# A change to a kernel

A Trainium2 kernel in Tile. Each change is traced through the code before it is run; then its result is given, and at the end why.

## The inputs

From the reference program:

~~~python
D_MODEL = 2048
BATCH = 1
SEQ = 512
DEPTH = 2
DIFF_HEADS = 8
DIFF_QK_DIM = 64
DIFF_V_DIM = 128
DIFF_WIDTH = DIFF_HEADS * DIFF_V_DIM
MLA_HEADS = 8
MLA_Q_RANK = 512
MLA_KV_RANK = 512
MLA_NOPE_DIM = 128
MLA_ROPE_DIM = 64
MLA_V_DIM = 128
MLA_WIDTH = MLA_HEADS * MLA_V_DIM
MIX_WIDTH = DIFF_WIDTH + MLA_WIDTH
IN_SIZES = (
    DIFF_HEADS * 2 * DIFF_QK_DIM,
    DIFF_HEADS * 2 * DIFF_QK_DIM,
    DIFF_WIDTH,
    DIFF_WIDTH,
    MLA_Q_RANK,
    MLA_KV_RANK,
    MLA_ROPE_DIM,
    MLA_WIDTH,
)
IN_WIDTH = sum(IN_SIZES)
ROPE_THETA = 10000.0
NUM_BUCKETS = 32
MAX_DISTANCE = 128
BLOCK_Q = 128
EPS = 1e-6
NEG_INF = -1e30
kernel_name = "hymba_diffattn_mla_hybrid"
_drawn_inputs = setup_inputs
def setup_inputs(seed: int = 0) -> dict:
    key = jax.random.key(seed)
    ks = jax.random.split(key, 12)
    f32 = jnp.float32
    x = jax.random.normal(ks[0], (BATCH, SEQ, D_MODEL), f32)
    norm_g = 1.0 + 0.02 * jax.random.normal(ks[1], (DEPTH, D_MODEL), f32)
    w_in = jax.random.normal(ks[2], (DEPTH, D_MODEL, IN_WIDTH), f32) * D_MODEL ** -0.5
    diff_lambda = 0.1 * jax.random.normal(ks[3], (DEPTH, 4, DIFF_QK_DIM), f32)
    diff_subln_g = 1.0 + 0.02 * jax.random.normal(ks[4], (DEPTH, DIFF_V_DIM), f32)
    rel_bias_table = 0.2 * jax.random.normal(ks[5], (NUM_BUCKETS, DIFF_HEADS), f32)
    mla_q_norm_g = 1.0 + 0.02 * jax.random.normal(ks[6], (DEPTH, MLA_Q_RANK), f32)
    w_uq = jax.random.normal(ks[7], (DEPTH, MLA_Q_RANK, MLA_HEADS * (MLA_NOPE_DIM + MLA_ROPE_DIM)), f32) * MLA_Q_RANK ** -0.5
    mla_kv_norm_g = 1.0 + 0.02 * jax.random.normal(ks[8], (DEPTH, MLA_KV_RANK), f32)
    w_ukv = jax.random.normal(ks[9], (DEPTH, MLA_KV_RANK, MLA_HEADS * (MLA_NOPE_DIM + MLA_V_DIM)), f32) * MLA_KV_RANK ** -0.5
    w_out = jax.random.normal(ks[10], (DEPTH, MIX_WIDTH, D_MODEL), f32) * MIX_WIDTH ** -0.5
    final_norm_g = 1.0 + 0.02 * jax.random.normal(ks[11], (D_MODEL,), f32)
    return {"x": x, "norm_g": norm_g, "w_in": w_in, "diff_lambda": diff_lambda,
            "diff_subln_g": diff_subln_g, "rel_bias_table": rel_bias_table,
            "mla_q_norm_g": mla_q_norm_g, "w_uq": w_uq, "mla_kv_norm_g": mla_kv_norm_g,
            "w_ukv": w_ukv, "w_out": w_out, "final_norm_g": final_norm_g}
def setup_inputs(seed=0):
    import zlib
    import numpy as np
    out = dict(_drawn_inputs(seed))
    spreads = {}
    factors = {'norm_g': 3.019,
     'diff_lambda': 3.331,
     'diff_subln_g': 6.796,
     'mla_q_norm_g': 8.0,
     'mla_kv_norm_g': 8.0,
     'final_norm_g': 2.905}
    for name, (base, spread) in spreads.items():
        noise = np.random.default_rng([zlib.crc32(name.encode()), seed]).standard_normal(out[name].shape)
        drawn = base * np.exp(spread * noise) if base else spread * noise
        out[name] = __import__('jax').numpy.asarray(drawn.astype(out[name].dtype))
    for name, factor in factors.items():
        out[name] = (out[name] * factor).astype(out[name].dtype)
    return out
~~~

## The kernel

This version passes the check below. Parts that the changes do not touch are left out, as marked.

~~~python
import math
from contextlib import ExitStack
import concourse.bass as bass
import concourse.tile as tile
from concourse import mybir
from concourse.masks import make_identity
from concourse._compat import with_exitstack
F32 = mybir.dt.float32
F32R = mybir.dt.float32r
AF = mybir.ActivationFunctionType
ALU = mybir.AluOpType
AX = mybir.AxisListType
P = 128
T = 512
D = 2048
KC = D // P
DEPTH = 2
EW = 6208
C_Q, C_K, C_V, C_Z = 0, 1024, 2048, 3072
C_CQ, C_CKV, C_KR, C_ZB = 4096, 4608, 5120, 5184
EPS = 1e-6
NH = 8
MLA_SCALE = 192.0 ** -0.5
class WStream:
    def __init__(self, nc, pool, dma_ahead=2, split_ahead=1):
        self.nc, self.pool = nc, pool
        self.descs, self.raw, self.parts = [], {}, {}
        self.nd = self.ns = self.i = 0
        self.da, self.sa = dma_ahead, split_ahead
    def _dma(self, i):
        views, width, _ = self.descs[i]
        r = self.pool.tile([P, 1024], F32, tag="raw", name=f"raw{i}", bufs=2)
        for dst, src in views:
            self.nc.sync.dma_start(out=dst(r), in_=src)
        self.raw[i] = r
    def _split(self, i):
        nc = self.nc
        _, width, kind = self.descs[i]
        r = self.raw.pop(i)
        a = self.pool.tile([P, 1024], F32R, tag="whi", name=f"whi{i}", bufs=2)
        b = self.pool.tile([P, 1024], F32R, tag="wlo", name=f"wlo{i}", bufs=2)
        if kind == "kr":
            for t, k0 in ((a, 0), (b, 8)):
                tv = t.rearrange("p (k s c) -> p k s c", s=2, c=64)
                rv = r.rearrange("p (k c) -> p k c", c=64)[:, k0:k0 + 8, :]
                nc.scalar.copy(out=tv[:, :, 0, :], in_=rv)
                nc.vector.tensor_tensor(out=tv[:, :, 1, :], in0=rv, in1=tv[:, :, 0, :].bitcast(F32), op=ALU.subtract)
        elif kind == "uq":
            rv = r[:, :768].rearrange("p (j c) -> p j c", c=192)
            for o, e, c0, c1 in ((0, 512, 0, 128), (512, 768, 128, 192)):
                av = a[:, o:e].rearrange("p (j c) -> p j c", j=4)
                bv = b[:, o:e].rearrange("p (j c) -> p j c", j=4)
                nc.scalar.copy(out=av, in_=rv[:, :, c0:c1])
                nc.vector.tensor_tensor(out=bv, in0=rv[:, :, c0:c1], in1=av.bitcast(F32), op=ALU.subtract)
        else:
            nc.scalar.copy(out=a[:, :width], in_=r[:, :width])
            nc.vector.tensor_tensor(out=b[:, :width], in0=r[:, :width], in1=a[:, :width].bitcast(F32), op=ALU.subtract)
        self.parts[i] = (a, b)
    def ahead(self):
        while self.nd < min(self.i + self.da, len(self.descs)):
            self._dma(self.nd)
            self.nd += 1
        while self.ns < min(self.i + self.sa, len(self.descs)):
            self._split(self.ns)
            self.ns += 1
    def get(self, ahead=True):
        i = self.i
        self.i += 1
        if ahead:
            self.ahead()
        return self.parts.pop(i)
def run_jobs(ws, jobs, steps):
    done = s = 0
    for _, gen in jobs:
        for _ in gen():
            done += 1
            while s < len(steps) and steps[s][0] <= done:
                steps[s][1]()
                s += 1
    for _, f in steps[s:]:
        f()
@with_exitstack
def trunk(ctx, tc, x, norm_g, w_in, diff_lambda, diff_subln_g, rel_bias_table, mla_q_norm_g,
          w_uq, mla_kv_norm_g, w_ukv, w_out, final_norm_g, onehot, tables, out):
    nc = tc.nc
    x2 = x[0]
    out2 = out[0]
    sb = ctx.enter_context(tc.tile_pool(name="sb", bufs=1))
    psum = ctx.enter_context(tc.tile_pool(name="psum", bufs=1, space=bass.MemoryType.PSUM))
    dram = ctx.enter_context(tc.tile_pool(name="dram", bufs=1, space=bass.MemoryType.DRAM))
# ... lines 91 to 93 left out
    def t_(shape, dt, tag, bufs):
        uid[0] += 1
        return sb.tile(shape, dt, tag=tag, name=f"{tag}_{uid[0]}", bufs=bufs)
    def p_(tag, bufs):
        uid[0] += 1
        return psum.tile([P, T], F32, tag=tag, name=f"p{tag}_{uid[0]}", bufs=bufs)
    def tmp():
        return t_([P, T], F32, "tmp", 4)
    def f32(ap):
        return ap.bitcast(F32)
    ws = WStream(nc, sb)
    def b_half(src2d, c0, r0):
        def dst(r):
            return r.rearrange("p (k c) -> p k c", c=P)
        return ([(dst, src2d[r0:r0 + 1024, c0:c0 + P].rearrange("(k p) c -> p k c", p=P))], 1024, "std")
    def b_kouter(src2d, c0, j):
        def dst(r):
            return r.rearrange("p (k c) -> p k c", c=T)
        return ([(dst, src2d[j * 256:(j + 1) * 256, c0:c0 + T].rearrange("(k p) c -> p k c", p=P))], 1024, "std")
    def b_kr(src2d):
        def dst(r):
            return r.rearrange("p (k c) -> p k c", c=64)
        return ([(dst, src2d[:, C_KR:C_KR + 64].rearrange("(k p) c -> p k c", p=P))], 1024, "kr")
    def b_uq(src2d, j, half):
        def dst(r):
            return r[:, :768].rearrange("p (k c) -> p k c", c=384)
        return ([(dst, src2d[half * 256:(half + 1) * 256, j * 384:(j + 1) * 384].rearrange("(k p) c -> p k c", p=P))], 768, "uq")
    def b_uk(src2d, h):
        def dst(r):
            return r[:, :512].rearrange("p (k c) -> p k c", c=P)
        return ([(dst, src2d[:, h * 256:h * 256 + P].rearrange("(k p) c -> p k c", p=P))], 512, "std")
    def b_uv(src2d, q, j):
        views = []
        for k in range(2):
            def dst(r, k=k):
                return r[:, k * T:(k + 1) * T].rearrange("p (h c) -> p h c", c=P)
            row = (2 * j + k) * P
            views.append((dst, src2d[row:row + P, q * 1024:(q + 1) * 1024].rearrange("p (h c) -> p h c", c=256)[:, :, P:]))
        return (views, 1024, "std")
    ident = sb.tile([P, P], F32, name="ident")
    make_identity(nc, ident)
    ones = sb.tile([P, P], F32R, name="ones")
    ones_f = sb.tile([P, P], F32, name="ones_f")
    nc.vector.memset(ones_f, 1.0)
    nc.vector.tensor_copy(out=ones, in_=ones_f)
    NG = 32 + 16 + 8 + 8 + 2
    graw = t_([NG, P], F32, "graw", 1)
    nc.sync.dma_start(out=graw[0:32, :], in_=norm_g.rearrange("l (k p) -> (l k) p", p=P))
    nc.sync.dma_start(out=graw[32:48, :], in_=final_norm_g.rearrange("(k p) -> k p", p=P))
    nc.sync.dma_start(out=graw[48:56, :], in_=mla_q_norm_g.rearrange("l (k p) -> (l k) p", p=P))
    nc.sync.dma_start(out=graw[56:64, :], in_=mla_kv_norm_g.rearrange("l (k p) -> (l k) p", p=P))
    nc.sync.dma_start(out=graw[64:66, :], in_=diff_subln_g)
    xt = [None] * KC
    def fetch_x(k):
        xt[k] = t_([P, 4, P], F32, "mb", 8)
        nc.scalar.dma_start(out=xt[k], in_=x2[:, k * P:(k + 1) * P].rearrange("(t p) c -> p t c", p=P))
    for k in range(8):
        fetch_x(k)
    gps = p_("acc", 3)
    nc.tensor.transpose(out=gps[:, :NG], in_=graw, identity=ident[:NG, :NG])
    g = sb.tile([P, NG], F32, name="g")
    nc.vector.tensor_copy(out=g, in_=gps[:, :NG])
    def g_norm(l, k):
        return g[:, l * 16 + k:l * 16 + k + 1]
    def g_fin(k):
        return g[:, 32 + k:33 + k]
    def g_q(l, k):
        return g[:, 48 + l * 4 + k:49 + l * 4 + k]
    def g_kv(l, k):
        return g[:, 56 + l * 4 + k:57 + l * 4 + k]
    lam_init = [0.8 - 0.6 * math.exp(-0.3 * l) for l in range(DEPTH)]
    gsub = sb.tile([P, 2], F32, name="gsub")
    for l in range(DEPTH):
        nc.vector.tensor_scalar(out=gsub[:, l:l + 1], in0=g[:, 64 + l:65 + l], scalar1=1.0 - lam_init[l], scalar2=None, op0=ALU.mult)
    xres = dram.tile([DEPTH, KC, P, T], F32, name="xres")
    xh, xl = [None] * KC, [None] * KC
    def split_into(k, src, scale):
        hi = t_([P, T], F32R, f"xh{k}", 1)
        lo = t_([P, T], F32R, f"xl{k}", 1)
        if scale is None:
            nc.scalar.copy(out=hi, in_=src)
            nc.vector.tensor_tensor(out=lo, in0=src, in1=f32(hi), op=ALU.subtract)
        else:
            nc.scalar.activation(out=hi, in_=src, func=AF.Copy, scale=scale)
            nc.vector.scalar_tensor_tensor(out=lo, in0=src, scalar=scale, in1=f32(hi), op0=ALU.mult, op1=ALU.subtract)
        return hi, lo
    def load_x(k):
        ps = p_("tp", 2)
# ... lines 182 to 188 left out
        xh[k], xl[k] = split_into(k, xr, g_norm(0, k))
        square_into(xr, k, KC - 1)
    def rsqrt_of(dst, src, n):
        shape = list(dst.shape)
        u, v = (tmp(), tmp()) if shape == [P, T] else [t_(shape, F32, f"rs{i}", 1) for i in range(2)]
        nc.vector.tensor_scalar(out=u, in0=src, scalar1=1.0 / n, scalar2=EPS, op0=ALU.mult, op1=ALU.add)
        nc.scalar.activation(out=dst, in_=u, func=AF.Ln)
        nc.scalar.activation(out=dst, in_=dst, func=AF.Exp, scale=-0.5)
        nc.vector.scalar_tensor_tensor(out=v, in0=u, scalar=-0.5, in1=dst, op0=ALU.mult, op1=ALU.mult)
        nc.vector.tensor_tensor(out=v, in0=v, in1=dst, op=ALU.mult)
        nc.vector.scalar_tensor_tensor(out=dst, in0=v, scalar=1.5, in1=dst, op0=ALU.add, op1=ALU.mult)
    st = {}
    def square_into(src, i, last):
        sq = tmp() if i else t_([P, T], F32, "gate", 1)
        nc.scalar.activation(out=sq, in_=src, func=AF.Square)
        if i == 0:
            st["sq"] = sq
        else:
            nc.vector.tensor_tensor(out=st["sq"], in0=st["sq"], in1=sq, op=ALU.add)
        if i == last:
            st["sum"] = ones_sum(st["sq"])
    def ones_sum(acc):
        hi = t_([P, T], F32R, "kr", 2)
        lo = t_([P, T], F32R, "kr", 2)
        nc.scalar.copy(out=hi, in_=acc)
        nc.vector.tensor_tensor(out=lo, in0=acc, in1=f32(hi), op=ALU.subtract)
        def mm():
            ps = p_("acc", 3)
            nc.tensor.matmul(ps, ones, hi, start=True, stop=False)
            nc.tensor.matmul(ps, ones, lo, start=False, stop=True)
            return ps
        return mm
    def mm3(acc, wh, wl, rh, rl, first, last):
        nc.tensor.matmul(acc, wh, rh, start=first, stop=False)
        nc.tensor.matmul(acc, wh, rl, start=False, stop=False)
        nc.tensor.matmul(acc, wl, rh, start=False, stop=last)
    def job_proj(src2d, c0, evac):
        ws.descs += [b_half(src2d, c0, 0), b_half(src2d, c0, 1024)]
        def gen():
            acc = p_("acc", 3)
            for half in range(2):
                hi, lo = ws.get()
                for k in range(8):
                    kc = half * 8 + k
                    c = slice(k * P, (k + 1) * P)
                    mm3(acc, hi[:, c], lo[:, c], xh[kc], xl[kc], kc == 0, kc == KC - 1)
                    if kc == KC - 1:
                        evac(acc)
                    if k % 2:
                        yield
        return 8, gen
    def job_kouter(src2d, c0, evac, xload):
        ws.descs += [b_kouter(src2d, c0, j) for j in range(8)]
        def gen():
            accs = [p_("acc", 3), p_("acc", 3), p_("s", 2), p_("s", 2)]
            xload(0)
            xload(1)
            for j in range(8):
                hi, lo = ws.get()
                for kk in range(2):
                    kc = 2 * j + kk
                    if kc + 2 < KC:
                        xload(kc + 2)
                    for i in range(4):
                        c = slice(kk * T + i * P, kk * T + (i + 1) * P)
                        mm3(accs[i], hi[:, c], lo[:, c], xh[kc], xl[kc], kc == 0, kc == KC - 1)
                        if kc == KC - 1:
                            evac(i)(accs[i])
                    yield
        return 16, gen
    def job_kr(src2d, evac):
        ws.descs.append(b_kr(src2d))
        def gen():
            acc = p_("acc", 3)
            ab = ws.get()
            for kc in range(KC):
                w = ab[kc // 8][:, (kc % 8) * P:(kc % 8 + 1) * P]
                nc.tensor.matmul(acc, w, xh[kc], start=kc == 0, stop=False)
                nc.tensor.matmul(acc, w, xl[kc], start=False, stop=kc == KC - 1)
                if kc == KC - 1:
                    evac(acc)
                if kc % 4 == 3:
                    yield
        return 4, gen
    def job_uq(src2d, j, which, evacs, cin, hold):
        ws.descs += [b_uq(src2d, j, 0), b_uq(src2d, j, 1)]
        def gen():
            blocks = [None, None]
            acc = {}
            for half in range(2):
                hi, lo = ws.get()
                for w in which:
                    if half == 0:
                        acc[w] = p_(*hold[w])
                    for k in range(2):
                        kc = half * 2 + k
                        o = {"a": k * 256, "b": k * 256 + P, "r": 512 + k * P}[w]
                        hw, lw = hi[:, o:o + P], lo[:, o:o + P]
                        c = cin[kc]
                        mm3(acc[w], hw, lw, c[:, 0, :], c[:, 1, :], kc == 0, kc == 3)
                    if half == 1:
                        evacs[w](acc[w])
                    yield
        return 2 * len(which), gen
    def job_uk(src2d, h, evac, cin):
        ws.descs.append(b_uk(src2d, h))
        def gen():
            hi, lo = ws.get()
            acc = p_("acc", 3)
            for kc in range(4):
                c = cin[kc]
                w = slice(kc * P, (kc + 1) * P)
                mm3(acc, hi[:, w], lo[:, w], c[:, 0, :], c[:, 1, :], kc == 0, kc == 3)
                if kc == 3:
                    evac(acc)
                if kc % 2:
                    yield
        return 2, gen
    def job_v(blocks, parts, scaled_by):
        ws.descs += blocks
        n = 2 * len(blocks)
        def gen():
            accs = [p_("acc", 3), p_("acc", 3), p_("acc", 3), p_("o", 1)]
            v = t_([P, 2, 4 * T], F32R, "v", 1)
            for j in range(len(blocks)):
                hi, lo = ws.get()
                for kk in range(2):
                    kc = 2 * j + kk
                    xhi, xlo = parts(kc)
                    w = slice(kk * T, (kk + 1) * T)
                    for t in range(4):
                        c = slice(t * P, (t + 1) * P)
                        nc.tensor.matmul(accs[t], xhi[:, c], hi[:, w], start=kc == 0, stop=False)
                        nc.tensor.matmul(accs[t], xhi[:, c], lo[:, w], start=False, stop=False)
                        nc.tensor.matmul(accs[t], xlo[:, c], hi[:, w], start=False, stop=kc == n - 1)
                        if kc == n - 1:
                            vh, vl = v[:, 0, t * T:(t + 1) * T], v[:, 1, t * T:(t + 1) * T]
                            if scaled_by is None:
                                nc.scalar.copy(out=vh, in_=accs[t])
                                nc.vector.tensor_tensor(out=vl, in0=accs[t], in1=f32(vh), op=ALU.subtract)
                            else:
                                r = rstd[1][:, t:t + 1]
                                nc.scalar.activation(out=vh, in_=accs[t], func=AF.Copy, scale=r)
                                nc.vector.scalar_tensor_tensor(out=vl, in0=accs[t], scalar=r, in1=f32(vh), op0=ALU.mult, op1=ALU.subtract)
                        if t % 2:
                            yield
            st["v"] = v
        return 2 * n, gen
    def job_out_half(l, d, accs, ms):
        ws.descs.append(b_half(w_out[l], d * P, 1024))
        def gen():
            accs[d] = p_("acc", 3)
            hi, lo = ws.get()
            for k in range(8):
                c = slice(k * P, (k + 1) * P)
                mm3(accs[d], hi[:, c], lo[:, c], *ms[k], k == 0, False)
                if k % 2:
                    yield
        return 4, gen
    def job_out_rest(l, d, accs, ms, evac):
        ws.descs.append(b_half(w_out[l], d * P, 0))
        def gen():
            hi, lo = ws.get()
            for k in range(8):
                c = slice(k * P, (k + 1) * P)
                mm3(accs[d], hi[:, c], lo[:, c], *ms[8 + k], False, k == 7)
                if k == 7:
                    evac(accs[d])
                if k % 2:
                    yield
        return 4, gen
    def job_out_pair(l, accs, ms, evac):
        ws.descs += [b_half(w_out[l], d * P, 0) for d in range(2)]
        def gen():
            ws_ = [ws.get(), None]
            for d in range(2):
                if d:
                    ws_[1] = ws.get(False)
                for k in range(7):
                    c = slice(k * P, (k + 1) * P)
                    mm3(accs[d], ws_[d][0][:, c], ws_[d][1][:, c], *ms[8 + k], False, False)
                    if k % 2 or k == 6:
                        yield
            for d in range(2):
                c = slice(7 * P, 8 * P)
                mm3(accs[d], ws_[d][0][:, c], ws_[d][1][:, c], *ms[15], False, True)
                evac(d)(accs[d])
            ws.ahead()
            yield
        return 9, gen
    rstd = [None, None]
    def scaled(acc, dst):
        nc.vector.tensor_tensor(out=dst, in0=acc, in1=rstd[0], op=ALU.mult)
    def split2(dst, src):
        nc.scalar.copy(out=dst[:, 0, :], in_=src)
        nc.vector.tensor_tensor(out=dst[:, 1, :], in0=src, in1=f32(dst[:, 0, :]), op=ALU.subtract)
    def evac_c(lst):
        def f(acc):
            ct = t_([P, T], F32, "ma", 8)
            scaled(acc, ct)
            i = len(lst)
            lst.append(ct)
            square_into(ct, i, 3)
        return f
    def finish_c(lst, dst, gfun):
        def f():
            ps = st["sum"]()
            rc = tmp()
            rsqrt_of(rc, ps, 512)
            for i in range(4):
                cn = tmp()
                nc.vector.scalar_tensor_tensor(out=cn, in0=lst[i], scalar=gfun(i), in1=rc, op0=ALU.mult, op1=ALU.mult)
                c = t_([P, 2, T], F32R, "mb", 8)
                split2(c, cn)
                dst.append(c)
        return f
    def rope_shift(src, n):
        rot = tmp()
        for b in range(0, n, 64):
            nc.scalar.activation(out=rot[b:b + 32, :], in_=src[b + 32:b + 64, :], func=AF.Copy, scale=-1.0)
            nc.scalar.copy(out=rot[b + 32:b + 64, :], in_=src[b:b + 32, :])
        return rot
    def rope(src, n):
        rot = rope_shift(src, n)
        a = tmp()
        nc.vector.tensor_tensor(out=a[:n], in0=src[:n], in1=st["cos"][:n], op=ALU.mult)
        nc.vector.tensor_tensor(out=rot[:n], in0=rot[:n], in1=st["sin"][:n], op=ALU.mult)
        nc.vector.tensor_tensor(out=a[:n], in0=a[:n], in1=rot[:n], op=ALU.add)
        return a
    def evac_kr(acc):
        b = tmp()
        nc.scalar.copy(out=b[0:64, :], in_=acc[64:128, :])
# ... lines 421 to 426 left out
        nc.scalar.copy(out=kb[0:64, :], in_=r[0:64, :])
        nc.scalar.copy(out=ka[64:128, :], in_=r[0:64, :])
        nc.vector.tensor_tensor(out=ka[0:64, :], in0=r[0:64, :], in1=f32(kb[0:64, :]), op=ALU.subtract)
        nc.vector.tensor_tensor(out=kb[64:128, :], in0=r[0:64, :], in1=f32(kb[0:64, :]), op=ALU.subtract)
        st["kr"] = (ka, kb)
    def evac_qr(acc):
        r = rope(acc, P)
        qa = t_([P, T], F32R, "sb", 2)
        qb = t_([P, T], F32R, "sb", 2)
        nc.scalar.copy(out=qa[0:64, :], in_=r[0:64, :])
        nc.scalar.copy(out=qb[64:128, :], in_=r[64:128, :])
        nc.vector.tensor_tensor(out=qa[64:128, :], in0=r[0:64, :], in1=f32(qa[0:64, :]), op=ALU.subtract)
        nc.vector.tensor_tensor(out=qb[0:64, :], in0=r[64:128, :], in1=f32(qb[64:128, :]), op=ALU.subtract)
        st["qr"] = (qa, qb)
    def evac_qn(acc):
        q = t_([P, 2, T], F32R, "qa", 1)
        split2(q, acc)
        st["q"] = q
    def evac_kn(acc):
        k = t_([P, 3, T], F32R, "ka", 1)
        split2(k, acc)
        st["k"] = k
# ... lines 449 to 461 left out
    def evac_dq(acc):
        q = tmp()
        scaled(acc, q)
        s = t_([P, 2, T], F32R, "qa", 1)
        nc.scalar.copy(out=s[0:64, 0, :], in_=q[0:64, :])
        nc.scalar.copy(out=s[64:128, 1, :], in_=q[64:128, :])
        nc.vector.tensor_tensor(out=s[64:128, 0, :], in0=q[0:64, :], in1=f32(s[0:64, 0, :]), op=ALU.subtract)
        nc.vector.tensor_tensor(out=s[0:64, 1, :], in0=q[64:128, :], in1=f32(s[64:128, 1, :]), op=ALU.subtract)
        st["q"] = s
# ... lines 471 to 474 left out
        nc.scalar.copy(out=s[:, 2, :], in_=k)
        nc.scalar.copy(out=s[64:128, 0, :], in_=k[0:64, :])
        nc.scalar.copy(out=s[0:64, 1, :], in_=k[64:128, :])
# ... lines 478 to 480 left out
    PTW = 13 * P
    def softmax(ps, n, bias, scale, tag):
        s = t_([P, T], F32, tag, 2)
        m = t_([P, 2], F32, "m", 8)
        nc.vector.tensor_tensor_reduce(out=s[:, :n], in0=ps[:, :n], in1=bias, scale=-scale, scalar=3.0e38,
                                       op0=ALU.add, op1=ALU.min, accum_out=m[:, 0:1])
        nc.scalar.activation(out=s[:, :n], in_=s[:, :n], func=AF.Exp, scale=-1.0, bias=m[:, 0:1], accum_out=m[:, 1:2])
        nc.vector.reciprocal(out=m[:, 1:2], in_=m[:, 1:2])
        return s, m
    def transpose_w(h, qb, w):
        ps = p_("tp", 2)
        for kb in range(qb + 1):
            nc.tensor.transpose(out=ps[:, kb * P:(kb + 1) * P], in_=w[:, kb * P:(kb + 1) * P], identity=ident)
        n = (qb + 1) * P
        def view(t):
            return t.rearrange("p (b c) -> p b c", c=P)[:, qb:4 * qb + 1:3, :]
        pv = ps[:, :n].rearrange("p (b c) -> p b c", c=P)
        nc.scalar.copy(out=view(h["ph"]), in_=pv)
        nc.vector.tensor_tensor(out=view(h["pl"]), in0=pv, in1=f32(view(h["ph"])), op=ALU.subtract)
    def av(h, kb):
        if kb == 0:
            h["o"] = p_("o", 1)
# ... lines 503 to 509 left out
    def new_pt(h):
        h["ph"] = t_([P, PTW], F32R, "pth", 1)
        h["pl"] = t_([P, PTW], F32R, "ptl", 1)
    def mla_steps(hd, done):
        parity = hd % 2
        h = {"e": hd % 4}
        def s_step(qb):
            def f():
                if qb == 0:
                    h.update(q=st["q"], k=st["k"], qr=st["qr"][parity])
                n = (qb + 1) * P
                c = slice(qb * P, (qb + 1) * P)
                ps = p_("s", 2)
                q, k, qr, (ka, kb) = h["q"], h["k"], h["qr"], st["kr"]
                mm3(ps[:, :n], q[:, 0, c], q[:, 1, c], k[:, 0, :n], k[:, 1, :n], True, False)
                if parity == 0:
                    nc.tensor.matmul(ps[:, :n], qr[:, c], ka[:, :n], start=False, stop=False)
                    nc.tensor.matmul(ps[:, :n], qr[0:64, c], kb[0:64, :n], start=False, stop=True)
                else:
                    nc.tensor.matmul(ps[:, :n], qr[:, c], kb[:, :n], start=False, stop=False)
                    nc.tensor.matmul(ps[:, :n], qr[64:128, c], ka[64:128, :n], start=False, stop=True)
                s, m = softmax(ps, n, st["mask"][:, 384 - qb * P:], MLA_SCALE, "sa")
                nc.vector.tensor_scalar(out=s[:, :n], in0=s[:, :n], scalar1=m[:, 1:2], scalar2=None, op0=ALU.mult)
                h[qb] = s
            return f
        def t_step(qb):
            def f():
                if qb == 0:
                    new_pt(h)
                transpose_w(h, qb, h.pop(qb))
            return f
        def av_step(kb):
            def f():
                if kb == 0:
                    h["v"] = st["v"]
                av(h, kb)
                if kb == 3:
                    m = t_([P, T], F32, "ma", 8)
                    nc.vector.tensor_tensor(out=m, in0=h["o"], in1=st["gates"].pop(0), op=ALU.mult)
                    done(m)
            return f
        return ([(2.5, s_step(0)), (3.5, s_step(1)), (5, t_step(0)), (5.5, s_step(2)), (7, t_step(1)),
                 (7.5, s_step(3)), (9.5, t_step(2)), (11, t_step(3))],
                [(0.5 + 0.5 * kb, av_step(kb)) for kb in range(4)])
    def diff_steps(l, hd, done):
        h = {"e": hd % 4}
        def s_step(qb):
            def f():
                if qb == 0:
                    h.update(q=st["q"], k=st["k"], b=st["bias"][hd])
                n = (qb + 1) * P
                c = slice(qb * P, (qb + 1) * P)
                p0, p1 = p_("s", 2), p_("s", 2)
                q, k = h["q"], h["k"]
                nc.tensor.matmul(p0[:, :n], q[:, 0, c], k[:, 0, :n], start=True, stop=False)
                nc.tensor.matmul(p1[:, :n], q[:, 1, c], k[:, 1, :n], start=True, stop=False)
                nc.tensor.matmul(p0[:, :n], q[0:64, 0, c], k[0:64, 2, :n], start=False, stop=True)
                nc.tensor.matmul(p1[:, :n], q[64:128, 1, c], k[64:128, 2, :n], start=False, stop=True)
                bias = h["b"][:, 384 - qb * P:]
                s0, m0 = softmax(p0, n, bias, 0.125, "sa")
                s1, m1 = softmax(p1, n, bias, 0.125, "sb")
                nc.vector.tensor_scalar(out=s0[:, :n], in0=s0[:, :n], scalar1=m0[:, 1:2], scalar2=None, op0=ALU.mult)
                nc.vector.tensor_tensor(out=m1[:, 1:2], in0=m1[:, 1:2], in1=nlam[:, l:l + 1], op=ALU.mult)
                nc.vector.scalar_tensor_tensor(out=s1[:, :n], in0=s1[:, :n], scalar=m1[:, 1:2], in1=s0[:, :n], op0=ALU.mult, op1=ALU.add)
                h[qb] = s1
            return f
        def t_step(qb):
            def f():
                if qb == 0:
                    new_pt(h)
                transpose_w(h, qb, h.pop(qb))
            return f
        def av_step(kb):
            def f():
                if kb == 0:
                    h["v"] = st["v"]
                av(h, kb)
                if kb == 3:
                    sq = tmp()
                    nc.scalar.activation(out=sq, in_=h["o"], func=AF.Square)
                    h["sum"] = ones_sum(sq)
            return f
        def fin():
            ps = h["sum"]()
            r = tmp()
            rsqrt_of(r, ps, 128)
            nc.vector.scalar_tensor_tensor(out=r, in0=h["o"], scalar=gsub[:, l:l + 1], in1=r, op0=ALU.mult, op1=ALU.mult)
            m = t_([P, T], F32, "mb", 8)
            nc.vector.tensor_tensor(out=m, in0=r, in1=st["gates"].pop(0), op=ALU.mult)
            done(m)
        return ([(3, s_step(0)), (4, s_step(1)), (6, t_step(0)), (7, s_step(2)), (9, t_step(1)),
                 (10, s_step(3)), (13, t_step(2)), (15, t_step(3))],
                [(0.5 + 0.5 * kb, av_step(kb)) for kb in range(4)] + [(5, fin)])
    nlam = sb.tile([P, 2], F32, name="nlam")
    brow = dram.tile([NH, P, 640], F32, name="brow")
    st["bias"] = {}
    def small_setup():
        lp = tmp()
        nc.gpsimd.dma_start(out=lp, in_=bass.AP(tensor=diff_lambda.tensor, offset=diff_lambda.offset, ap=[[0, P], [1, 512]]))
        lv = lp.rearrange("p (l a b c) -> p l a b c", l=2, a=2, b=2)
        pr = tmp()
        prv = pr[:, :256].rearrange("p (l a c) -> p l a c", l=2, a=2)
        for l in range(2):
            nc.vector.tensor_tensor(out=prv[:, l], in0=lv[:, l, :, 0, :], in1=lv[:, l, :, 1, :], op=ALU.mult)
        es = sb.tile([P, 4], F32, name="es")
        nc.vector.reduce_sum(out=es, in_=pr[:, :256].rearrange("p (a c) -> p a c", c=64), axis=AX.X)
        nc.scalar.activation(out=es, in_=es, func=AF.Exp)
        for l in range(2):
            nc.vector.tensor_tensor(out=nlam[:, l:l + 1], in0=es[:, 2 * l + 1:2 * l + 2], in1=es[:, 2 * l:2 * l + 1], op=ALU.subtract)
            nc.vector.tensor_scalar(out=nlam[:, l:l + 1], in0=nlam[:, l:l + 1], scalar1=-lam_init[l], scalar2=None, op0=ALU.add)
        tab = sb.tile([33, NH], F32, name="tab")
        nc.gpsimd.dma_start(out=tab[0:32, :], in_=rel_bias_table)
        nc.vector.tensor_scalar(out=tab[0:32, :], in0=tab[0:32, :], scalar1=8.0, scalar2=None, op0=ALU.mult)
        nc.vector.memset(tab[32:33, :], -8.0e30)
        oh = t_([33, 640], F32, "ptl", 1)
        nc.gpsimd.dma_start(out=oh, in_=onehot)
        tv = t_([NH, 640], F32, "pth", 1)
        for o, n in ((0, 512), (512, 128)):
            ps = p_("acc", 3)
            nc.tensor.matmul(ps[:NH, :n], tab, oh[:, o:o + n], start=True, stop=True)
            nc.vector.tensor_copy(out=tv[:, o:o + n], in_=ps[:NH, :n])
        nc.gpsimd.dma_start(out=brow, in_=bass.AP(tensor=tv.tensor, offset=tv.offset, ap=[list(tv.ap[0]), [0, P], [1, 640]]))
    def load_bias(hd):
        b = t_([P, T], F32, "cs", 3)
        v = brow[hd]
        nc.gpsimd.dma_start(out=b, in_=bass.AP(tensor=v.tensor, offset=v.offset + 127, ap=[[639, P], [1, T]]))
        st["bias"][hd] = b
    def load_tables():
        for i, n in enumerate(("cos", "sin", "mask")):
            st[n] = t_([P, T], F32, "cs", 3)
            nc.gpsimd.dma_start(out=st[n], in_=tables[i])
    def stats_x():
        ps = st["sum"]()
        r = t_([P, T], F32, "rstd", 1)
        rsqrt_of(r, ps, D)
        rstd[0] = r
        r4 = t_([P, 4], F32, "rstd4", 1)
        rsqrt_of(r4, token_sums(), D)
        rstd[1] = r4
    def token_sums():
        ps = p_("acc", 3)
        for t in range(4):
            nc.tensor.matmul(ps[:, t:t + 1], st["sq"][:, t * P:(t + 1) * P], ones_f[:, 0:1], start=t == 0, stop=t == 3)
        return ps[:, 0:4]
    units = []
    def add(jobs, *steps):
        units.append((jobs, sorted((s for ss in steps for s in ss), key=lambda s: s[0])))
    ms = {}
    xnew = {}
    yt = {}
    for l in range(DEPTH):
        wi = w_in[l]
        last = l == DEPTH - 1
        cq, ckv, cqn, ckvn = [], [], [], []
        ecq, eckv = evac_c(cq), evac_c(ckv)
        def z_job(c0, wi=wi):
            return job_proj(wi, c0, evac_z)
        if l == 0:
            add([job_kouter(wi, C_CQ, lambda i, e=ecq: e, load_x)], [(14, stats_x)])
        else:
            add([job_proj(wi, C_CQ + i * P, ecq) for i in range(4)], [(3, stats_x)])
        add([job_proj(wi, C_CKV + i * P, eckv) for i in range(4)],
            [(0.5, load_tables), (4, finish_c(cq, cqn, lambda i, l=l: g_q(l, i)))],
            [(16, small_setup)] if l == 0 else [])
        add([job_kr(wi, evac_kr)], [(2, finish_c(ckv, ckvn, lambda i, l=l: g_kv(l, i)))])
        mix = [None] * 16
        def keep(i, mix=mix):
            def f(m):
                mix[i] = m
            return f
        hold = {"a": ("acc", 3), "r": ("acc", 3), "b": ("acc", 3)}
        ev = {"a": evac_qn, "r": evac_qr, "b": evac_qn}
        def q_job(h, l=l, cqn=cqn):
            return job_uq(w_uq[l], h // 2, ("a", "r") if h % 2 == 0 else ("b",), ev, cqn, hold)
        def k_job(h, l=l, ckvn=ckvn):
            return job_uk(w_ukv[l], h, evac_kn, ckvn)
        def v_mla(q, l=l, ckvn=ckvn):
            return job_v([b_uv(w_ukv[l], q, j) for j in range(2)], lambda kc: (ckvn[kc][:, 0, :], ckvn[kc][:, 1, :]), None)
        def v_diff(q, wi=wi):
            return job_v([b_kouter(wi, C_V + q * T, j) for j in range(8)], lambda kc: (xh[kc], xl[kc]), True)
        def d_jobs(h, wi=wi):
            return [job_proj(wi, C_Q + h * P, evac_dq), job_proj(wi, C_K + h * P, evac_dk)]
        add([q_job(0), k_job(0)])
        tail = []
        for h in range(NH):
            jobs = [z_job(C_ZB + h * P)] + ([v_mla(h // 4)] if h % 4 == 0 else [])
            jobs += [k_job(h + 1), q_job(h + 1)] if h < NH - 1 else d_jobs(0)
            steps, after = mla_steps(h, keep(8 + h))
            add(jobs, tail, steps)
            tail = after
        accs = {}
        mslot = {}
        def split_mix(lo, hi_, mix=mix, ms=mslot):
            def f():
                for i in range(lo, hi_):
                    e = 8 + i if i < 8 else i - 8
                    ms[i] = split_into(i, mix[e], None)
            return f
        def out_evac(d, l=l, last=last):
            def f(acc):
                r = st["res"].pop(d)
                xn = t_([P, T], F32, "ma" if d < 8 or last else "mb", 8)
                nc.vector.tensor_tensor(out=xn, in0=acc, in1=r, op=ALU.add)
                if not last:
                    nc.gpsimd.dma_start(out=xres[l + 1, d], in_=xn)
                square_into(xn, d, -1 if last else KC - 1)
                if last:
                    nc.scalar.activation(out=xn, in_=xn, func=AF.Copy, scale=g_fin(d))
                xnew[d] = xn
            return f
        def load_res(d, l=l):
            def f():
                r = t_([P, T], F32, "cs", 3)
                nc.gpsimd.dma_start(out=r, in_=xres[l, d])
                st.setdefault("res", {})[d] = r
            return f
        for h in range(NH):
            steps, after = diff_steps(l, h, keep(h))
            bias = [(0, lambda h=h: [load_bias(i) for i in ((0, 1) if h == 0 else (h + 1,)) if i < NH])]
            if h < NH - 1:
                add([z_job(C_Z + h * P)] + ([v_diff(h // 4)] if h % 4 == 0 else []) + d_jobs(h + 1), bias, tail, steps)
                tail = after
            else:
                add([z_job(C_Z + h * P), job_out_half(l, 0, accs, mslot), job_out_half(l, 1, accs, mslot)],
                    [(0, load_res(0)), (0, load_res(1)), (5, split_mix(0, 8)), (12, split_mix(8, 15))], tail, steps)
                add([job_out_pair(l, accs, mslot, out_evac)],
                    [(p, f) for p, f in after[:-1]], [(4, after[-1][1]), (4, split_mix(15, 16)), (5, load_res(2))])
        def tail_steps(d):
            def f():
                ps = p_("tp", 2)
                for t in range(4):
                    nc.tensor.transpose(out=ps[:, t * P:(t + 1) * P], in_=xnew[d][:, t * P:(t + 1) * P], identity=ident)
                half, o = divmod(d, 8)
                for t in range(4):
                    if o == 0:
                        yt[t, half] = t_([P, 1024], F32, "mb", 8)
                    eng = nc.scalar.copy if t % 2 else nc.vector.tensor_copy
                    eng(out=yt[t, half][:, o * P:(o + 1) * P], in_=ps[:, t * P:(t + 1) * P])
            return f
        def next_split(l=l):
            for k in range(KC):
                xh[k], xl[k] = split_into(k, xnew[k], g_norm(l + 1, k))
        for d in range(2, KC):
            pre = [(1, load_res(d + 1))] if d + 1 < KC else []
            post = [(2, tail_steps(d - 1))] if last else []
            if last and d == 2:
                post = [(1, tail_steps(0)), (3, tail_steps(1))]
            add([job_out_half(l, d, accs, mslot), job_out_rest(l, d, accs, mslot, out_evac(d))], pre, post)
        if not last:
            add([], [(0, next_split)])
        else:
            add([], [(0, tail_steps(KC - 1))])
    def finish():
        r = sb.tile([P, 4], F32, name="rfin")
        rsqrt_of(r, token_sums(), D)
        for half in range(2):
            for t in range(4):
                y = yt[t, half]
                if t % 2:
                    nc.scalar.activation(out=y, in_=y, func=AF.Copy, scale=r[:, t:t + 1])
                else:
                    nc.vector.tensor_scalar(out=y, in0=y, scalar1=r[:, t:t + 1], scalar2=None, op0=ALU.mult)
                nc.sync.dma_start(out=out2[t * P:(t + 1) * P, half * 1024:(half + 1) * 1024], in_=y)
    ws.ahead()
    for jobs, steps in units:
        run_jobs(ws, jobs, steps)
    finish()
_INS = ['x', 'norm_g', 'w_in', 'diff_lambda', 'diff_subln_g', 'rel_bias_table', 'mla_q_norm_g',
        'w_uq', 'mla_kv_norm_g', 'w_ukv', 'w_out', 'final_norm_g']
_OUTS = [((1, 512, 2048), 'float32')]
def _shape_constants():
    import numpy as np
# ... lines 782 to 791 left out
    inv = f(1.0) / (f(10000.0) ** (np.arange(0, 64, 2, dtype=f) / f(64)))
    ang = np.arange(T, dtype=f)[:, None] * inv[None, :].astype(f)
    ang = np.concatenate([ang, ang, ang, ang], axis=1).T
    mask = np.where(np.arange(T)[None, :] - 384 > np.arange(P)[:, None], f(-1e30), f(0))
    return onehot, np.stack([np.cos(ang), np.sin(ang), mask]).astype(f)
def kernel(**inputs):
# ... lines 798 to 806 left out
    for name, a in given:
        a = _np.ascontiguousarray(a)
        arrays[f"in_{name}_dram"] = a
        args.append(nc.dram_tensor(f"in_{name}_dram", a.shape, _mybir.dt.from_np(a.dtype), kind="ExternalInput").ap())
    for i, (shape, dtype) in enumerate(_OUTS):
        dt = _mybir.dt.from_np(_np.dtype(dtype))
        args.append(nc.dram_tensor(f"out_{i}_dram", shape, dt, kind="ExternalOutput").ap())
# ... lines 814 to 819 left out
~~~

## The check

Each version is built for the chip and then run in the instruction-level simulator with its race detector on. The run must end, and the outputs must be finite and agree with the reference within bounds. A version can fail by a data race, a semaphore race, a deadlock, NaN or inf, wrong values, a read of memory that it has not written, or a refusal by the build. The simulator fills memory that was never written with NaN and refuses most reads of bytes that still belong to an earlier tile. Tile gives a tile its slot at its first write; tiles of one tag take their slots in the order in which the code first writes them, while other ready work may be reordered; a deadlock over slots is found when the kernel is built.

## Change 1, to the kernel above

~~~diff
--- before.py
+++ after.py
@@ -45,13 +45,6 @@
                 rv = r.rearrange("p (k c) -> p k c", c=64)[:, k0:k0 + 8, :]
                 nc.scalar.copy(out=tv[:, :, 0, :], in_=rv)
                 nc.vector.tensor_tensor(out=tv[:, :, 1, :], in0=rv, in1=tv[:, :, 0, :].bitcast(F32), op=ALU.subtract)
-        elif kind == "uq":
-            rv = r[:, :768].rearrange("p (j c) -> p j c", c=192)
-            for o, e, c0, c1 in ((0, 512, 0, 128), (512, 768, 128, 192)):
-                av = a[:, o:e].rearrange("p (j c) -> p j c", j=4)
-                bv = b[:, o:e].rearrange("p (j c) -> p j c", j=4)
-                nc.scalar.copy(out=av, in_=rv[:, :, c0:c1])
-                nc.vector.tensor_tensor(out=bv, in0=rv[:, :, c0:c1], in1=av.bitcast(F32), op=ALU.subtract)
         else:
             nc.scalar.copy(out=a[:, :width], in_=r[:, :width])
             nc.vector.tensor_tensor(out=b[:, :width], in0=r[:, :width], in1=a[:, :width].bitcast(F32), op=ALU.subtract)
@@ -114,14 +107,19 @@
         def dst(r):
             return r.rearrange("p (k c) -> p k c", c=64)
         return ([(dst, src2d[:, C_KR:C_KR + 64].rearrange("(k p) c -> p k c", p=P))], 1024, "kr")
-    def b_uq(src2d, j, half):
-        def dst(r):
-            return r[:, :768].rearrange("p (k c) -> p k c", c=384)
-        return ([(dst, src2d[half * 256:(half + 1) * 256, j * 384:(j + 1) * 384].rearrange("(k p) c -> p k c", p=P))], 768, "uq")
-    def b_uk(src2d, h):
-        def dst(r):
-            return r[:, :512].rearrange("p (k c) -> p k c", c=P)
-        return ([(dst, src2d[:, h * 256:h * 256 + P].rearrange("(k p) c -> p k c", p=P))], 512, "std")
+    def uq_view(src2d, c0, n):
+        return src2d[:, c0:c0 + n].rearrange("(k p) c -> p k c", p=P)
+    def b_uq(src2d, j):
+        def part(o, n):
+            return lambda r: r.rearrange("p (k c) -> p k c", c=256)[:, :, o:o + n]
+        return ([(part(0, 192), uq_view(src2d, j * 384, 192)), (part(192, 64), uq_view(src2d, j * 384 + 320, 64))], 1024, "std")
+    def b_uk(kv2d, h, uq2d=None):
+        def dst(o):
+            return lambda r: r[:, o:o + 512].rearrange("p (k c) -> p k c", c=P)
+        views = [(dst(0), uq_view(kv2d, h * 256, P))]
+        if uq2d is not None:
+            views.append((dst(512), uq_view(uq2d, h * 192, P)))
+        return (views, 512 * len(views), "std")
     def b_uv(src2d, q, j):
         views = []
         for k in range(2):
@@ -222,17 +220,18 @@
         nc.tensor.matmul(acc, wh, rh, start=first, stop=False)
         nc.tensor.matmul(acc, wh, rl, start=False, stop=False)
         nc.tensor.matmul(acc, wl, rh, start=False, stop=last)
-    def job_proj(src2d, c0, evac):
-        ws.descs += [b_half(src2d, c0, 0), b_half(src2d, c0, 1024)]
+    def job_proj(src2d, c0, evac, halves=(0, 1)):
+        ws.descs += [b_half(src2d, c0, half * 1024) for half in halves]
         def gen():
             acc = p_("acc", 3)
-            for half in range(2):
+            for i, half in enumerate(halves):
                 hi, lo = ws.get()
                 for k in range(8):
                     kc = half * 8 + k
                     c = slice(k * P, (k + 1) * P)
-                    mm3(acc, hi[:, c], lo[:, c], xh[kc], xl[kc], kc == 0, kc == KC - 1)
-                    if kc == KC - 1:
+                    end = i == 1 and k == 7
+                    mm3(acc, hi[:, c], lo[:, c], xh[kc], xl[kc], i == 0 and k == 0, end)
+                    if end:
                         evac(acc)
                     if k % 2:
                         yield
@@ -270,40 +269,36 @@
                 if kc % 4 == 3:
                     yield
         return 4, gen
-    def job_uq(src2d, j, which, evacs, cin, hold):
-        ws.descs += [b_uq(src2d, j, 0), b_uq(src2d, j, 1)]
-        def gen():
-            blocks = [None, None]
-            acc = {}
-            for half in range(2):
-                hi, lo = ws.get()
-                for w in which:
-                    if half == 0:
-                        acc[w] = p_(*hold[w])
-                    for k in range(2):
-                        kc = half * 2 + k
-                        o = {"a": k * 256, "b": k * 256 + P, "r": 512 + k * P}[w]
-                        hw, lw = hi[:, o:o + P], lo[:, o:o + P]
-                        c = cin[kc]
-                        mm3(acc[w], hw, lw, c[:, 0, :], c[:, 1, :], kc == 0, kc == 3)
-                    if half == 1:
-                        evacs[w](acc[w])
-                    yield
-        return 2 * len(which), gen
-    def job_uk(src2d, h, evac, cin):
-        ws.descs.append(b_uk(src2d, h))
+    def job_uq(src2d, j, cin):
+        ws.descs.append(b_uq(src2d, j))
         def gen():
             hi, lo = ws.get()
-            acc = p_("acc", 3)
-            for kc in range(4):
-                c = cin[kc]
-                w = slice(kc * P, (kc + 1) * P)
-                mm3(acc, hi[:, w], lo[:, w], c[:, 0, :], c[:, 1, :], kc == 0, kc == 3)
-                if kc == 3:
-                    evac(acc)
-                if kc % 2:
-                    yield
-        return 2, gen
+            for o, evac in ((P, evac_qr), (0, evac_qn)):
+                acc = p_("acc", 3)
+                for kc in range(4):
+                    c = cin[kc]
+                    w = slice(kc * 256 + o, kc * 256 + o + P)
+                    mm3(acc, hi[:, w], lo[:, w], c[:, 0, :], c[:, 1, :], kc == 0, kc == 3)
+                    if kc == 3:
+                        evac(acc)
+                    if kc % 2:
+                        yield
+        return 4, gen
+    def job_uk(kv2d, h, ckv, uq2d=None, cq=None):
+        ws.descs.append(b_uk(kv2d, h, uq2d))
+        def gen():
+            hi, lo = ws.get()
+            for o, evac, cin in ((0, evac_kn, ckv), (512, evac_qn, cq))[:1 if uq2d is None else 2]:
+                acc = p_("acc", 3)
+                for kc in range(4):
+                    c = cin[kc]
+                    w = slice(o + kc * P, o + (kc + 1) * P)
+                    mm3(acc, hi[:, w], lo[:, w], c[:, 0, :], c[:, 1, :], kc == 0, kc == 3)
+                    if kc == 3:
+                        evac(acc)
+                    if kc % 2:
+                        yield
+        return 4, gen
     def job_v(blocks, parts, scaled_by):
         ws.descs += blocks
         n = 2 * len(blocks)
@@ -594,8 +589,9 @@
             r = tmp()
             rsqrt_of(r, ps, 128)
             nc.vector.scalar_tensor_tensor(out=r, in0=h["o"], scalar=gsub[:, l:l + 1], in1=r, op0=ALU.mult, op1=ALU.mult)
-            m = t_([P, T], F32, "mb", 8)
-            nc.vector.tensor_tensor(out=m, in0=r, in1=st["gates"].pop(0), op=ALU.mult)
+            nc.vector.tensor_tensor(out=r, in0=r, in1=st["gates"].pop(0), op=ALU.mult)
+            m = t_([P, 2, T], F32R, "mb", 8)
+            split2(m, r)
             done(m)
         return ([(3, s_step(0)), (4, s_step(1)), (6, t_step(0)), (7, s_step(2)), (9, t_step(1)),
                  (10, s_step(3)), (13, t_step(2)), (15, t_step(3))],
@@ -667,54 +663,53 @@
         if l == 0:
             add([job_kouter(wi, C_CQ, lambda i, e=ecq: e, load_x)], [(14, stats_x)])
         else:
-            add([job_proj(wi, C_CQ + i * P, ecq) for i in range(4)], [(3, stats_x)])
+            add([job_proj(wi, C_CQ + i * P, ecq, (1, 0)) for i in range(4)], [(4.5, stats_x)])
         add([job_proj(wi, C_CKV + i * P, eckv) for i in range(4)],
             [(0.5, load_tables), (4, finish_c(cq, cqn, lambda i, l=l: g_q(l, i)))],
             [(16, small_setup)] if l == 0 else [])
         add([job_kr(wi, evac_kr)], [(2, finish_c(ckv, ckvn, lambda i, l=l: g_kv(l, i)))])
         mix = [None] * 16
-        def keep(i, mix=mix):
+        mslot = {}
+        def keep(i, mix=mix, mslot=mslot):
             def f(m):
                 mix[i] = m
-            return f
-        hold = {"a": ("acc", 3), "r": ("acc", 3), "b": ("acc", 3)}
-        ev = {"a": evac_qn, "r": evac_qr, "b": evac_qn}
-        def q_job(h, l=l, cqn=cqn):
-            return job_uq(w_uq[l], h // 2, ("a", "r") if h % 2 == 0 else ("b",), ev, cqn, hold)
-        def k_job(h, l=l, ckvn=ckvn):
-            return job_uk(w_ukv[l], h, evac_kn, ckvn)
+                if i < 8:
+                    mslot[8 + i] = (m[:, 0, :], m[:, 1, :])
+            return f
+        def kq_jobs(h, l=l, cqn=cqn, ckvn=ckvn):
+            if h % 2:
+                return [job_uk(w_ukv[l], h, ckvn, w_uq[l], cqn)]
+            return [job_uq(w_uq[l], h // 2, cqn), job_uk(w_ukv[l], h, ckvn)]
         def v_mla(q, l=l, ckvn=ckvn):
             return job_v([b_uv(w_ukv[l], q, j) for j in range(2)], lambda kc: (ckvn[kc][:, 0, :], ckvn[kc][:, 1, :]), None)
         def v_diff(q, wi=wi):
             return job_v([b_kouter(wi, C_V + q * T, j) for j in range(8)], lambda kc: (xh[kc], xl[kc]), True)
         def d_jobs(h, wi=wi):
             return [job_proj(wi, C_Q + h * P, evac_dq), job_proj(wi, C_K + h * P, evac_dk)]
-        add([q_job(0), k_job(0)])
+        add(kq_jobs(0))
         tail = []
         for h in range(NH):
             jobs = [z_job(C_ZB + h * P)] + ([v_mla(h // 4)] if h % 4 == 0 else [])
-            jobs += [k_job(h + 1), q_job(h + 1)] if h < NH - 1 else d_jobs(0)
+            jobs += kq_jobs(h + 1) if h < NH - 1 else d_jobs(0)
             steps, after = mla_steps(h, keep(8 + h))
             add(jobs, tail, steps)
             tail = after
         accs = {}
-        mslot = {}
-        def split_mix(lo, hi_, mix=mix, ms=mslot):
-            def f():
-                for i in range(lo, hi_):
-                    e = 8 + i if i < 8 else i - 8
-                    ms[i] = split_into(i, mix[e], None)
-            return f
+        def split_mix(mix=mix, ms=mslot):
+            for i in range(8):
+                ms[i] = split_into(i, mix[8 + i], None)
         def out_evac(d, l=l, last=last):
             def f(acc):
                 r = st["res"].pop(d)
-                xn = t_([P, T], F32, "ma" if d < 8 or last else "mb", 8)
+                xn = t_([P, T], F32, "ma", 8) if d < 8 or last else tmp()
                 nc.vector.tensor_tensor(out=xn, in0=acc, in1=r, op=ALU.add)
                 if not last:
                     nc.gpsimd.dma_start(out=xres[l + 1, d], in_=xn)
                 square_into(xn, d, -1 if last else KC - 1)
                 if last:
                     nc.scalar.activation(out=xn, in_=xn, func=AF.Copy, scale=g_fin(d))
+                elif d >= 8:
+                    xh[d], xl[d] = split_into(d, xn, g_norm(l + 1, d))
                 xnew[d] = xn
             return f
         def load_res(d, l=l):
@@ -731,23 +726,24 @@
                 tail = after
             else:
                 add([z_job(C_Z + h * P), job_out_half(l, 0, accs, mslot), job_out_half(l, 1, accs, mslot)],
-                    [(0, load_res(0)), (0, load_res(1)), (5, split_mix(0, 8)), (12, split_mix(8, 15))], tail, steps)
+                    [(0, load_res(0)), (0, load_res(1)), (6, split_mix)], tail, steps)
                 add([job_out_pair(l, accs, mslot, out_evac)],
-                    [(p, f) for p, f in after[:-1]], [(4, after[-1][1]), (4, split_mix(15, 16)), (5, load_res(2))])
+                    [(p, f) for p, f in after[:-1]], [(4, after[-1][1]), (5, load_res(2))])
         def tail_steps(d):
             def f():
                 ps = p_("tp", 2)
                 for t in range(4):
                     nc.tensor.transpose(out=ps[:, t * P:(t + 1) * P], in_=xnew[d][:, t * P:(t + 1) * P], identity=ident)
-                half, o = divmod(d, 8)
+                q, o = divmod(d, 4)
                 for t in range(4):
                     if o == 0:
-                        yt[t, half] = t_([P, 1024], F32, "mb", 8)
+                        i = 4 * q + t
+                        yt[t, q] = t_([P, T], F32, f"x{'hl'[i // 8]}{8 + i % 8}", 1)
                     eng = nc.scalar.copy if t % 2 else nc.vector.tensor_copy
-                    eng(out=yt[t, half][:, o * P:(o + 1) * P], in_=ps[:, t * P:(t + 1) * P])
+                    eng(out=yt[t, q][:, o * P:(o + 1) * P], in_=ps[:, t * P:(t + 1) * P])
             return f
         def next_split(l=l):
-            for k in range(KC):
+            for k in range(8):
                 xh[k], xl[k] = split_into(k, xnew[k], g_norm(l + 1, k))
         for d in range(2, KC):
             pre = [(1, load_res(d + 1))] if d + 1 < KC else []
@@ -762,14 +758,14 @@
     def finish():
         r = sb.tile([P, 4], F32, name="rfin")
         rsqrt_of(r, token_sums(), D)
-        for half in range(2):
+        for q in range(4):
             for t in range(4):
-                y = yt[t, half]
+                y = yt[t, q]
                 if t % 2:
                     nc.scalar.activation(out=y, in_=y, func=AF.Copy, scale=r[:, t:t + 1])
                 else:
                     nc.vector.tensor_scalar(out=y, in0=y, scalar1=r[:, t:t + 1], scalar2=None, op0=ALU.mult)
-                nc.sync.dma_start(out=out2[t * P:(t + 1) * P, half * 1024:(half + 1) * 1024], in_=y)
+                nc.sync.dma_start(out=out2[t * P:(t + 1) * P, q * T:(q + 1) * T], in_=y)
     ws.ahead()
     for jobs, steps in units:
         run_jobs(ws, jobs, steps)
~~~

### Trace

1. The diff, hunk by hunk.
 - `_split`: the "uq" branch goes.
 - `b_uq` becomes one 1024-wide block of two DMAs into one `raw` tile. `b_uk` gains an optional second view at columns 512 to 1023. `uq_view` is new.
 - `job_proj` gains `halves`, which touches the start and stop flags and the order of kc.
 - `job_uq` and `job_uk` are rewritten over PSUM tag `acc`.
 - `fin`: `m` becomes `[P, 2, T]` F32R in tag `mb`, filled by `split2`.
 - Layer 1 cq jobs take `(1, 0)`, and `stats_x` moves from 3 to 4.5.
 - `keep` fills `mslot[8 + i]`. `kq_jobs` replaces `q_job` and `k_job`. `split_mix` covers only 0 to 7.
 - `out_evac`: for layer 0 and d >= 8, `xn` is a `tmp()` and is split at once into tags `xh{d}`, `xl{d}`.
 - The last-head units call `split_mix` at 6.
 - `tail_steps`: `yt[t, q]` is `[P, T]` in tags xh8..xh15, xl8..xl15. `next_split` covers k < 8. `finish` stores 16 tiles.

2. Weight layout of `b_uq`. The tile is viewed as 4 blocks of 256 columns. `part(0, 192)` takes w_uq columns j*384 to +192, which are head 2j nope (128) and rope (64). `part(192, 64)` takes j*384+320 to +384, the rope of head 2j+1 (192 + 128 = 320). Together 4*(192+64) = 1024 columns are written, exactly the width that "std" splits. `part` receives `o` and `n` as arguments, so the two lambdas do not share a late value. In `job_uq`, `o = P` reads columns kc*256+128 to +256, both ropes side by side, which is what `evac_qr` expects (rows 0:64 even head, 64:128 odd head). `o = 0` reads the even nope. kc runs 0..3, and the last slice ends at 3*256+256 = 1024.

3. `b_uk`. For h=3 with uq: the kv view reads column 768 (3*256), width 128, k=4, giving 512 columns. The uq view reads 3*192 = 576, the start of head 3, into 512..1023. Width is 512*2. For even h the width is 512 and only `w` up to 512 is read, because `[:1 if uq2d is None else 2]` keeps one entry. No unwritten column is multiplied. The odd entry pairs `evac_qn` with `cq`, the right normalised input.

4. Does the order of `ws.descs` still match the order of `ws.get()`? `kq_jobs(0)` appends uq(0), uk(0) and the generators run in that order. In unit h the list is z, v if h%4==0, then kq: descriptors are appended as the calls are made, left to right. `job_proj` with `(1, 0)` appends row 1024 first and its loop takes half 1 first. Each job calls get once per descriptor. `whi`/`wlo` with 2 buffers hold the current and the next block, as `sa=1` asks, and `job_out_pair` keeps its `get(False)`. The streams agree.

5. Are q, k, qr captured before they are replaced? In unit h, `s_step(0)` at 2.5 fires at yield 3, and `s_step(3)` at 7.5 fires at yield 8, the end of z_job. New evacuations start after yield 8 (16 with v_mla). For h=1, uq(1) runs `evac_qr` before yield 10 and `evac_qn` before 12, and then uk runs `evac_kn`. All readers of the old `qa`, `ka` and both `sb` tiles have been emitted, so each one-slot wait has only earlier instructions behind it. For h=0, uk(1) replaces k and q and leaves `st["qr"]`, which head 1 needs with parity 1. Yield totals are 12 or more, so `t_step(3)` at 11 still fits. `evac_qr` in the first unit needs `st["cos"]`; `load_tables` at 0.5 of the ckv unit wrote it.

6. `job_proj` flags. With `(1, 0)`: i=0, k=0 gives start on kc 8; i=1, k=7 gives stop on kc 7. With `(0, 1)` they fall on kc 0 and kc 15 as before. One start per accumulation group holds, in its own `acc` tile.

7. `stats_x` at 4.5. It runs at yield 5; the first layer 1 evacuation, which reads `rstd[0]`, comes just before yield 8. PSUM `acc` then holds the projection, the sum and the token sums: three of three, and the last two are released by the `rsqrt_of` reads. `st["sq"]` (tag `gate`) is read by `token_sums` before `evac_c` asks for that tag again. Closed.

8. `mb` slots. The largest tile was already 4096 bytes (`[P, 2, T]` F32R), so no growth. The eight diff `m` tiles take the eight slots after cqn and ckvn, whose last reads are in `kq_jobs(7)`, in an MLA unit before any `fin`. They then stay until `job_out_rest` of d=15. Would anyone else want `mb` meanwhile? The old users were `xn` for d >= 8 and `yt`; both have moved. Layer 1's `finish_c` comes after all of layer 0's output jobs. No wait cycle is left in this tag.

9. `mslot` contents. `keep(h)` with i = h < 8 writes ms[8+h]; rest jobs use `*ms[8 + k]` with w_out rows 0..1023, the diff width. `split_mix` gives ms[0..7] from mix[8..15], the MLA outputs, used with rows 1024 on. In the head 7 unit `fin` of head 6 is at 5, so ms[8..14] exist before `job_out_pair`. `fin` of head 7 is at 4 of the pair unit, and `ms[15]` is read only after the eighth yield. Both entries are 2-D F32R slices written by `split2`, with the same producers as `c` in `finish_c`. `split_mix` is passed as the function itself and its parameters all have defaults bound to this layer.

10. `split_mix` at 6 rewrites tags xh0..xh7. z_job reads xh[0..7] in yields 1..4, and yields 5..8 read xh[8..15], whose tags are untouched. The first `job_out_half` starts after yield 8.

11. Layer 0, d >= 8. `split_into(d, xn, g_norm(1, d))` opens tags xh8..xh15 anew. Is an old tile there still needed? The old holders were read last by z_job(7); ms[8..15] live in `mb` now. `xn` in `tmp` (4 slots) is read by the residual DMA, the square and the split; with `sq` that makes two tiles per d, and each later wait is on earlier reads. `xnew[d]` for d >= 8 is not read afterwards in layer 0, since `next_split` stops at 8. Layer 1 reads xh[8..15] from these splits and xh[0..7] from `next_split`, which follows the last reader of ms[0..7].

12. Output tiles. i = 4q+t runs 0..15, giving 16 distinct tags: xh8..xh15, then xl8..xl15. d=0 allocates yt[0..3, 0]; d=7 writes column 3*128 of q=1; d=15 does the same for q=3. Every `[P, 512]` tile is filled by four blocks. The first write is in the d=2 unit of the last layer, long after z_job(7) read these tags. The store puts q*512 on, matching d*128. The `ma` tiles of `xnew` are released by the transposes as before.

13. Engine legality. The copies and subtractions in `split2(m, r)` are SBUF to SBUF on full partitions. The in-place gate product reads and writes identical addresses element for element; the Trainium skill's warning on VectorE concerns partially overlapping operands, and its 2x_2P mode excludes two-tensor operations. `evac_z`, `evac_dk` and `evac_kr` are partly left out; nothing printed changes their inputs.

14. Weighing. No printed line gives a fault. The riskiest new access is the reuse of xh8..xh15 for the early split and for `yt` while the output projection still runs. It closes on `mslot[8 + i] = (m[:, 0, :], m[:, 1, :])`, which takes the diff operands out of those tags. The forecast is that the version passes; what remains is an unseen use of a tag in the omitted lines.

Verdict before the run: it passes the check (chance of passing: 91 in 100).

### Result

The version passed the check.

## Why change 1 passed

A near version read memory that it had not written, or went out of bounds:

~~~text
RuntimeError: Attempt to read data for sbuf tensor whi17_1004 (id: 194) accessed memory that's potentially conflicting with
  - whi15_931 (line 40, id: 184)
~~~

From that version to this one:

~~~diff
--- before.py
+++ after.py
@@ -680,5 +680,5 @@
             if h % 2:
                 return [job_uk(w_ukv[l], h, ckvn, w_uq[l], cqn)]
-            return [job_uk(w_ukv[l], h, ckvn), job_uq(w_uq[l], h // 2, cqn)]
+            return [job_uq(w_uq[l], h // 2, cqn), job_uk(w_ukv[l], h, ckvn)]
         def v_mla(q, l=l, ckvn=ckvn):
             return job_v([b_uv(w_ukv[l], q, j) for j in range(2)], lambda kc: (ckvn[kc][:, 0, :], ckvn[kc][:, 1, :]), None)
@@ -687,5 +687,5 @@
         def d_jobs(h, wi=wi):
             return [job_proj(wi, C_Q + h * P, evac_dq), job_proj(wi, C_K + h * P, evac_dk)]
-        add(kq_jobs(0)[::-1])
+        add(kq_jobs(0))
         tail = []
         for h in range(NH):
~~~

The most fragile place is the coupling between construction order and run order. `ws.descs.append(b_uq(src2d, j))` and `ws.descs.append(b_uk(kv2d, h, uq2d))` run when the jobs are built; `ws.get()` hands blocks out when the generators run. The lines that keep them equal are `return [job_uq(w_uq[l], h // 2, cqn), job_uk(w_ukv[l], h, ckvn)]` and `add(kq_jobs(0))`.

The near version built uk before uq, then reversed only the finished list with `add(kq_jobs(0)[::-1])`, so `job_uq` ran first and took the uk block. Counting descriptors: 8 for `job_kouter`, 8 for the ckv projections, 1 for kr, so that block is number 17, the message's `whi17`. Its width is 512, and "std" writes only `a[:, :width]`. `job_uq` with `o = P` reads 128:256, 384:512, then 640:768 at kc = 2, never written in block 17. With `bufs=2`, blocks 15 and 17 share a slot, which matches `whi15` as the other tile. That kc = 2 is the first bad read is likely; the message names only the tiles.

The deciding rule, blocks served in append order, comes from the code; refusing bytes of an earlier tile comes from the check's statement and the message.

On a chip. No chip run of this version is shown, and a pass in the simulator leaves that open.

The trace in hindsight. Step 4 decided it: it compared the append order with the get order and named `kq_jobs(0)`. Steps 2 and 3 supplied the widths, 1024 for uq and 512 for an even-head uk, though the trace did not say that a swap would read unwritten columns. Step 13 notes that `evac_z`, `evac_dk` and `evac_kr` are partly left out; the pass settles in the simulator the doubt about an unseen tag use in step 14. That step ranked the reuse of xh8..xh15 as riskiest, whereas the near version broke at the block order.

To carry over. When a change reorders or merges jobs that append to a shared weight stream while being built, compare the append order with the order in which their generators call `ws.get()`, above all where a built list is reversed and the blocks differ in width.
